# Modulated mixer block with gated convolutional feed-forward and final row norm

A Trainium2 kernel in Tile, and a series of changes to it. Each change is traced through the code, then its result is given.

The kernel carries 2,048 tokens of width 1,024 through a mixing stage, an up projection with a convolution, a down projection and a final row norm. During the mixing stage background generators on `bg_q` form the modulation vectors: `ada_block` stores two gate rows in `g_d`, and `w_down_ops` multiplies `w_down` by the second row and stores the result in `wd_d`. The up projection forms seven block products per unit on the tensor engine; `after` combines them, and `put_m` stores the result in `m_d`. The down projection also uses seven block products, `q` = 0 to 6, each summed over `NJ` = 11 steps into eight PSUM banks; `evict`, `odd_sum` and the closures on `side` gather them with the rows of `xn_d` into `even` (first 1,024 tokens) and `odd` (the rest). Tile supplies the semaphores and hands out the slots of each tag, while `pin` and `Kept` hold chosen instructions in program order.

## The inputs

The reference program's inputs, by name, type and shape:

~~~text
x: float32 [1, 2048, 1024]
c: float32 [1, 1024]
ctx: float32 [1, 256, 1024]
c_ctx: float32 [1024]
w_ada: float32 [1, 1024, 6144]
b_ada: float32 [1, 6144]
norm_mix: float32 [1, 1024]
norm_ffn: float32 [1, 1024]
w_in: float32 [1, 1024, 3584]
lb_logits_fwd: float32 [1, 512]
lb_logits_bwd: float32 [1, 512]
hg_norm: float32 [1, 512]
sgu_norm_g: float32 [1, 512]
sgu_norm_b: float32 [1, 512]
w_spatial: float32 [1, 4, 128, 128]
b_spatial: float32 [1, 4, 128]
w_out: float32 [1, 1024, 1024]
w_up: float32 [1, 1024, 5632]
conv_w: float32 [1, 3, 3, 2816]
conv_b: float32 [1, 2816]
w_down: float32 [1, 2816, 1024]
norm_final: float32 [1024]
~~~

## The kernel

This version passes the check below. Parts that the changes do not touch are left out, as marked.

~~~python
from contextlib import ExitStack, nullcontext
import numpy as np
import concourse.bass as bass
from concourse import mybir
from concourse.masks import make_identity
from concourse._compat import with_exitstack
F32 = mybir.dt.float32
F32R = mybir.dt.float32r
BF16 = mybir.dt.bfloat16
U8 = mybir.dt.uint8
AF = mybir.ActivationFunctionType
ALU = mybir.AluOpType
PSUM = bass.MemoryType.PSUM
DRAM = bass.MemoryType.DRAM
P = 128
D = 1024
NK = D // P
SEQ = 2048
TH = SEQ // 2
NCH = TH // P
CTX = 256
HW = 512
NH = 4
FF = 2816
NF = FF // P
GW = 64
RH = TH // GW
EPS = 1e-6
LV = [1, 2, 4, 8, 16, 32, 64]
AL = 512
def level_masks():
# ... lines 32 to 38 left out
    return np.ascontiguousarray(np.stack(m, 1).reshape(P, 8 * P).astype(np.float32))
def view(t, off, dims):
    return bass.AP(t.tensor, t.offset + off, [list(t.ap[0])] + [list(d) for d in dims])
class Tensor:
    def __init__(self, engine):
        self.engine, self.t = engine, 0.0
# ... lines 45 to 50 left out
    def transpose(self, out, in_, identity):
        self.t += 0.109
        return self.engine.transpose(out, in_, identity)
class Kept:
    def __init__(self, engine, pin):
        self.engine, self.pin = engine, pin
    def __getattr__(self, name):
        f = getattr(self.engine, name)
        return lambda *a, **kw: self.pin(f(*a, **kw))
@with_exitstack
def tile_trunk(ctx, tc, x, c, cx, c_ctx, w_ada, b_ada, norm_mix, norm_ffn, w_in, hg_norm, sgu_g, sgu_b,
               w_sp, b_sp, w_out, w_up, conv_w, conv_b, w_down, norm_final, masks, out):
    nc = tc.nc
    V, S, G, T = nc.vector, nc.scalar, nc.gpsimd, Tensor(nc.tensor)
    ld = nc.sync.dma_start
    st = nc.sync.dma_start
    pin = tc.keep_in_program_order
    x = x[0]
    w_ada, w_in, w_out, w_up, w_down = w_ada[0], w_in[0], w_out[0], w_up[0], w_down[0]
    cst = ctx.enter_context(tc.tile_pool(name="cst", bufs=1))
    dr = ctx.enter_context(tc.tile_pool(name="dr", bufs=1, space=DRAM))
    ident = cst.tile([P, P], F32, name="ident")
    make_identity(nc, ident)
    ones = cst.tile([P, P], F32, name="ones")
    G.memset(ones, 1.0)
    vec = cst.tile([P, 50], F32, name="vec")
    taps = cst.tile([P, 9 * NF], F32, name="taps")
    mhalf = cst.tile([P, 8], F32, name="mhalf")
    G.memset(mhalf, -0.5)
    nmix, nffn, hgn, sgg, sgb, cvb = (vec[:, 0:8], vec[:, 8:16], vec[:, 16:20], vec[:, 20:24], vec[:, 24:28], vec[:, 28:50])
    a1 = cst.tile([P, 2, 8], F32, name="a1")
    s1 = cst.tile([P, 2, 8], F32, name="s1")
    a2 = cst.tile([P, 8], F32, name="a2")
    s2 = cst.tile([P, 8], F32, name="s2")
    cs2 = cst.tile([P, 8, 2], F32, name="cs2")
    g_d = dr.tile([2, D], F32, name="g_d")
    oT_d = [dr.tile([P, NK, TH], F32, name=f"oT{hh}") for hh in range(2)]
    xh_d = dr.tile([P, NK, TH], F32, name="xh_d")
    xl_d = dr.tile([P, NK, TH], F32, name="xl_d")
    wo_d = dr.tile([P, NK, 2, D], F32, name="wo_d")
    wd_d = [dr.tile([P, 2, D], F32, name=f"wd{j}") for j in range(NF // 2)]
    xn_d = [dr.tile([P, D], F32, name=f"xn{i}") for i in range(2 * NCH)]
    def rstd(pool, ss, n, scale, bias=EPS, keep=lambda i: i, out=None):
        r = pool.tile([P, 8], F32, tag="rs", name="rs")
        keep(G.tensor_scalar(out=r[:, :n], in0=ss, scalar1=scale, scalar2=bias, op0=ALU.mult, op1=ALU.add))
        r2 = pool.tile([P, 8], F32, tag="rs2", name="rs2") if out is None else out
        G.tensor_tensor(out=r2[:, :n], in0=r[:, :n], in1=mhalf[:, :n], op=ALU.pow)
        return r2
    def split(hi, lo, raw, eng=None, keep=lambda i: i):
        keep(S.copy(hi, raw))
        (eng or G).tensor_sub(lo, raw, hi.bitcast(F32))
    def mm3(ps, lhi, llo, rhi, rlo, first, last):
        T.matmul(ps, lhi, rhi, start=first, stop=False)
        T.matmul(ps, lhi, rlo, start=False, stop=False)
        T.matmul(ps, llo, rhi, start=False, stop=last)
    class Pump:
        def __init__(self):
            self.tasks, self.soon, self.at = [], [], 0.0
        def add(self, g):
            self.tasks.append(g)
        def later(self, fn, wait):
            self.soon.append((T.t + wait, fn))
        def step(self):
            while self.tasks:
                try:
                    wait = next(self.tasks[0])
                except StopIteration:
                    self.tasks.pop(0)
                    continue
                self.at = T.t + wait
# ... lines 121 to 128 left out
        def drain(self):
            while self.tasks:
                self.step()
        def flush(self):
            while self.soon:
                todo, self.soon = self.soon, []
                for _, fn in todo:
                    fn()
    hg_q, bg_q = Pump(), Pump()
    def slot():
        hg_q.slot()
        bg_q.slot()
    es1, esh, esk, esw = ExitStack(), ExitStack(), ExitStack(), ExitStack()
    with es1:
        ps = es1.enter_context(tc.tile_pool(name="ps1", bufs=1, space=PSUM, reuse_waits="tile"))
        p1 = es1.enter_context(tc.tile_pool(name="p1", bufs=1, reuse_waits="tile"))
        pm = es1.enter_context(tc.tile_pool(name="pm", bufs=1, reuse_waits="tile"))
        pk = esk.enter_context(tc.tile_pool(name="pk", bufs=1, side="right", reuse_waits="tile"))
        ph = esh.enter_context(tc.tile_pool(name="ph", bufs=1, side="right", reuse_waits="tile"))
        wa = [p1.tile([P, NK, TH], F32, tag=t, name="wa", align_bytes=AL) for t in ("xl", "xh")]
        wsT = pm.tile([P, NH, P], F32, name="wsT")
        rh = pm.tile([P, NH, P], F32, name="rh")
        msk = pm.tile([P, 8, P], U8, name="msk")
        hf = [pm.tile([P, P], F32, name=f"hf{h}") for h in range(NH)]
        hb = [pm.tile([P, P], F32, name=f"hb{h}") for h in range(NH)]
        tb0 = [pm.tile([P, NCH], F32, name=f"tb0_{h}") for h in range(NH)]
        def bank(tag):
            return ps.tile([P, 512], F32, tag=tag, name=tag, bufs={"pj": 3, "sc": 2, "mi": 3}[tag])
        def raw_tile():
            return p1.tile([P, D], F32, tag="raw", name="raw", bufs=3)
        w_raw, w_free = {}, [0, 1]
        def load_raw(key):
            raw = raw_tile().rearrange("p (k c) -> p k c", c=P)
            ld(raw, w_in[:, key[0]:key[0] + P].rearrange("(k p) c -> p k c", p=P))
            w_raw[key] = raw
        def split_w(key):
# ... lines 165 to 167 left out
            hi = p1.tile([P, NK, P], F32R, tag=f"whi{at}", name="whi", align_bytes=AL)
            lo = p1.tile([P, NK, P], F32R, tag=f"wlo{at}", name="wlo", align_bytes=AL)
            split(hi, lo, raw, V)
            return hi, lo, at
        def x_sums():
            return pm.tile([P, 8], F32, tag="xss", name="xss", bufs=2)
        def x_square(xs, ss, i0=0, keep=pin):
            for i, xt in enumerate(xs):
                jk = pm.tile([P, D], BF16, tag="acc", name="xjk")
                keep(S.activation(jk, xt, AF.Square, accum_out=ss[:, i0 + i:i0 + i + 1]))
        def x_scale(xs, ss, keep=pin):
            r = rstd(pm, ss[:, :len(xs)], len(xs), 1.0 / D, keep=keep)
            for i, xt in enumerate(xs):
                keep(V.tensor_scalar(out=xt, in0=xt, scalar1=r[:, i:i + 1], scalar2=None, op0=ALU.mult))
        def x_mod(pt, which, k, hi, lo, n, eng):
            fl = pm.tile([P, 512], F32, tag="sig", name="xfl", bufs=2)
            V.tensor_scalar(out=fl[:, :n], in0=pt, scalar1=a1[:, which, k:k + 1], scalar2=s1[:, which, k:k + 1],
                            op0=ALU.mult, op1=ALU.add)
            split(hi, lo, fl[:, :n], eng)
        def rows_of(src, t0, n):
            return [src[(t0 + i) * P:(t0 + i + 1) * P, :] for i in range(n)]
        cc = pm.tile([P, 2, 8], F32, name="cc")
        ld(cc[:, 0, :], c[0].rearrange("(p k) -> p k", k=8))
        ld(cc[:, 1, :], c_ctx.rearrange("(p k) -> p k", k=8))
        sg = pm.tile([P, 2, 8], F32, name="sg")
# ... lines 193 to 196 left out
        acc = ph.tile([P, 2, 512], F32, tag="qs", name="acc")
        G.memset(acc, 0.0)
        def load_ada(g, qs=(0, 1)):
            for q in (qs,) if isinstance(qs, int) else qs:
                t = wa[g // 2][:, 4 * (g % 2) + 2 * q:4 * (g % 2) + 2 * q + 2, :]
                wts[g, q] = t.rearrange("p a (b e) -> p (a b) e", e=512)
                ld(wts[g, q], wv[:, 4 * q:4 * q + 4, g * 512:(g + 1) * 512])
        bc = pm.tile([P, 16], F32, name="bc")
        def ada_products(g, k0, k1):
            if k0 == 0:
                pa[g] = bank("pj")
            for k in range(k0, k1):
                T.matmul(pa[g][:2, :], cs2[:, k, :], wts[g, k // 4][:, k % 4, :], start=(k == 0), stop=(k == 7))
        def ada_rows(g, tag):
            rows[g] = pm.tile([2, 512], F32, tag=tag, name="rows", bufs=2)
            S.copy(rows[g], pa.pop(g)[:2, :])
        def ada_columns(g):
            o = 128 + 16 * g
            for j in range(4):
                T.transpose(small[:, o + 2 * j:o + 2 * j + 2], rows[g][:, j * P:(j + 1) * P], ident[:2, :2])
            put_ada(g, small[:, o:o + 8].rearrange("p (j w) -> p w j", w=2), 0, 2)
        def ada_sums(w, k0, k1):
            for k in range(k0, k1):
                V.scalar_tensor_tensor(out=acc[:, w, :], in0=wts[1, k // 4][:, k % 4, :], scalar=cs2[:, k, w:w + 1],
                                       in1=acc[:, w, :], op0=ALU.mult, op1=ALU.add)
        def ada_ones(w, to, o):
            for j in range(4):
                T.matmul(to[:, o + 2 * j:o + 2 * j + 2], acc[:, w, j * P:(j + 1) * P], ones[:, :2], start=True, stop=True)
            put_ada(1, to[:, o:o + 8].rearrange("p (j u) -> p u j", u=2)[:, :1, :], w, w + 1)
# ... lines 226 to 231 left out
        chl = pk.tile([P, NK, CTX], F32R, tag="F", name="ch", align_bytes=AL)
        cll = ph.tile([P, NK, CTX], F32R, tag="Q", name="cl", align_bytes=AL)
        def ctx_mod(k):
            pt = pct[k // 2][:, (k % 2) * 256:(k % 2) * 256 + 256]
            sc, sh = a1[:, 1, k:k + 1], s1[:, 1, k:k + 1]
            fl = pm.tile([P, 512], F32, tag="sig", name="xfl", bufs=2)
# ... lines 238 to 245 left out
        def ctx_products(c, ks):
            hi, lo, _ = nxt[c, CTX]
            pj = opened[c, CTX]
            for k in ks:
                mm3(pj[:, :CTX], hi[:, k, :], lo[:, k, :], chl[:, k, :], cll[:, k, :], k == 0, False)
        xg = [ph.tile([P, D], F32, tag=t, name="xg", bufs=2) for t in ("vt", "vt", "sgt", "sgt")]
        x_rows = [x[i * P:(i + 1) * P, :] for i in range(2 * NCH)]
        with tc.manual_schedule():
# ... lines 254 to 256 left out
            vr = pm.tile([66, P], F32, tag="gu", name="vr", bufs=2)
# ... lines 258 to 311 left out
        xl = p1.tile([P, NK, TH], F32R, tag="xl", name="xl", align_bytes=AL)
        xh = p1.tile([P, NK, TH], F32R, tag="xh", name="xh", align_bytes=AL)
# ... lines 314 to 323 left out
        def x_start():
            xk = [pk.tile([P, 2, D], F32, tag="K", name="xk", bufs=2, align_bytes=AL) for i in range(2)]
# ... lines 326 to 343 left out
        def x_second():
            xk = pk.tile([P, 2, D], F32, tag="K", name="xk2", bufs=2, align_bytes=AL)
            sp = pk.tile([P, 4, 512], F32R, tag="K", name="sp", bufs=2, align_bytes=AL)
# ... lines 347 to 370 left out
        def misc():
            for l in range(0, 8, 4):
                mf = pm.tile([P, 4, P], F32, tag="gu", name="mf", bufs=2)
# ... lines 374 to 376 left out
            wsr = pm.tile([P, NH, P], F32, tag="nt", name="wsr", bufs=2)
            ld(wsr, w_sp[0].rearrange("h p q -> p h q"))
            bsb = pm.tile([P, NH, P], F32, tag="nt", name="bsb", bufs=2)
# ... lines 380 to 393 left out
        def conv_taps():
            cw = conv_w[0].rearrange("a b (f p) -> (a b f) p", p=P)
            for i in range(2):
                tr = pm.tile([99, P], F32, tag="nt", name="tr", bufs=2)
                ld(tr, cw[i * 99:(i + 1) * 99, :])
                yield 5.0
                pv = bank("mi")
                T.transpose(pv[:, :99], tr, ident[:99, :99])
                V.tensor_copy(taps[:, i * 99:(i + 1) * 99], pv[:, :99])
# ... lines 403 to 414 left out
        def next_tot(tot, W, B):
            nb = W // B
            od = B in (1, 4, 16, 64)
            t2 = ph.tile([P, 2 * (W // (2 if od else 4))], F32, tag=f"T{int(od)}", name="tot")
            t2 = t2[:, :nb].rearrange("p (d n) -> p d n", d=2)
            pin(V.tensor_mul(t2, tot[:, :, 0::2], tot[:, :, 1::2]))
            return t2
        def run_banks(banks, peek=None):
            keys = [(b[0], b[2]) for b in banks]
            tail = [(peek, 512)] if peek is not None else []
            for i, (col, n0, n, sink, pre) in enumerate(banks):
# ... lines 426 to 447 left out
                if keys[i] not in keys[i + 1:]:
                    w_free.append(nxt.pop(keys[i])[2])
        def tile_banks(col, sink, W=TH, pre=None):
            return [(col, n0, min(512, W), sink, pre if n0 == 0 else None) for n0 in range(0, W, 512)]
        def sink_gate(F, K, d_t, d_k):
            def f(n0, n, pj):
                S.activation(F[:, d_t, n0:n0 + n], pj, AF.Sigmoid)
                S.activation(K[:, d_k, n0:n0 + n], pj, AF.Sigmoid, scale=-1.0)
            return f
        def sink_gate_x(F, K, d_t, d_k):
            def f(n0, n, pj):
                S.activation(F[:, d_t, n0:n0 + n], pj, AF.Sigmoid)
                if d_k == 0:
                    o = view(K, n0, [[TH + 1, 2], [2, n // 2]])
                else:
                    o = view(K, n0 + TH, [[1 - TH, 2], [2, n // 2]])
                S.activation(o, pj.rearrange("p (m h) -> p h m", h=2), AF.Sigmoid, scale=-1.0)
            return f
        def level_keys(K, B, tot):
            W, nb = TH, TH // B
            K2 = pk.tile([P, 2, W], F32, tag="K", name="K2", bufs=2, align_bytes=AL)
# ... lines 469 to 485 left out
        def sink_v(vt):
            def f(n0, n, pj):
                vc = pm.tile([P, 512], F32, tag="vv", name="vv", bufs=2)
                S.copy(vc[:, :n], pj)
                def g():
                    pt = bank("mi")
                    for i in range(n // P):
                        T.transpose(pt[:, i * P:(i + 1) * P], vc[:, i * P:(i + 1) * P], ident)
                    S.copy(vt[:, n0:n0 + n], pt[:, :n])
                hg_q.later(g, 2.2)
            return f
        def ctx_state(h, F, K, vt):
# ... lines 498 to 507 left out
            kt = ph.tile([P, 512], F32, tag="on", name="ckt", bufs=2)
# ... lines 509 to 515 left out
            for d, dst in ((0, hf[h]), (1, hb[h])):
                a, b = (0, 1) if d == 0 else (1, 0)
                t = ph.tile([P, P], F32, tag="cdh", name="cdh", bufs=2)
# ... lines 519 to 522 left out
        def need(q, what):
            while what not in done:
                assert q.tasks
                q.step()
        def marked(g, what):
            yield from g
            done.add(what)
        cS = ph.tile([P, 4, CTX], F32, tag="S", name="cS")
        cf = ph.tile([P, NCH + 1, P], F32, tag="fs", name="cf")
        cb = ph.tile([P, NCH + 1, P], F32, tag="bst", name="cb")
# ... lines 533 to 550 left out
        def ctx_last():
            hg_q.add(marked(ctx_state(NH - 1, *sets[1]), ("ctx", NH - 1)))
        qb_d = [dr.tile([P, TH], F32, name=f"qb{h}") for h in range(NH)]
        op_d = [dr.tile([P, TH], F32, name=f"op{h}") for h in range(NH)]
        dh_d = [dr.tile([P, TH], F32, name=f"dh{h}") for h in range(NH)]
        sg_d = [dr.tile([P, TH], F32, name=f"sg{h}") for h in range(NH)]
        def sgu(hh, h):
# ... lines 558 to 563 left out
            def su(n0, n, pj):
                u[n0] = pm.tile([P, 512], F32, tag="gu", name="gu", bufs=2)
                S.activation(u[n0], pj, AF.Gelu)
                both(n0)
            def sv(n0, n, pj):
                gv = pm.tile([P, 512], F32, tag="vv", name="gv", bufs=2)
                S.activation(gv, pj, AF.Gelu)
                def ln():
# ... lines 572 to 574 left out
                    bs = pm.tile([P, 4, 6], F32, tag="bs", name="bs", bufs=2)
                    mv = pm.tile([P, 4, 2], F32, tag="mv", name="mv", bufs=2)
# ... lines 577 to 580 left out
                    nt = pm.tile([P, 512], F32, tag="nt", name="nt", bufs=2)
# ... lines 582 to 598 left out
        def gate_later(hh, h, g0, on, r, sg):
            at = {"key": (hh, h), "to": (hh, h, g0, on, sg), "r": r}
            gates.append(at)
            hg_q.later(lambda: o_scale(at), 4.0)
            hg_q.later(lambda: gate_now(at), 7.5)
        def o_scale(at):
            r, on = at.pop("r", None), at["to"][3]
            if r is not None:
                V.tensor_mul(on.rearrange("p (c q) -> p c q", q=P), on.rearrange("p (c q) -> p c q", q=P),
                             view(r, 0, [[1, 4], [0, P]]))
# ... lines 609 to 613 left out
        def gates_done():
            while gates:
                gate_now(gates[0])
        def o_tile():
            return ph.tile([P, 512], F32, tag="on", name="on", bufs=2)
        def o_norm(o):
            ss = ph.tile([P, 4], F32, tag="oss", name="oss", bufs=2)
            for i in range(4):
                jk = ph.tile([P, P], BF16, tag="ojk", name="ojk", bufs=2)
                S.activation(jk, o[:, i * P:(i + 1) * P], AF.Square, accum_out=ss[:, i:i + 1])
            return rstd(ph, ss, 4, 1.0 / P, out=ph.tile([P, 8], F32, tag="rk", name="rk", bufs=2))
        def o_gate(hh, h, g0, on, sg):
# ... lines 626 to 628 left out
            ot = pm.tile([P, 512], F32, tag="ot", name="ot", bufs=2)
# ... lines 630 to 645 left out
        def hg(hh, h, F, K, qs, vt, sgt):
            kd = ph.tile([P, TH], F32, tag="T1", name="kd")
            V.tensor_add(kd, K[:, 0, :], K[:, 1, :])
            Q = ph.tile([P, 2, TH], F32, tag="Q", name="Q", align_bytes=AL)
# ... lines 650 to 652 left out
            sc = ph.tile([P, NCH, P], F32, tag="S", name="sc")
# ... lines 654 to 662 left out
            for l, B in enumerate(LV):
# ... lines 664 to 679 left out
                K = level_keys(K, B, tot)
# ... lines 681 to 684 left out
            kt = pk.tile([P, 2, TH], F32, tag="K", name="kt", bufs=2, align_bytes=AL)
# ... lines 686 to 697 left out
            fs = ph.tile([P, NCH + 1, P], F32, tag="fs", name="fs")
            bs_ = ph.tile([P, NCH + 1, P], F32, tag="bst", name="bs_")
# ... lines 700 to 719 left out
            for g in range(0, NCH, 4):
# ... lines 721 to 735 left out
                else:
                    ot = pm.tile([P, 512], F32, tag="ot", name="op", bufs=2)
# ... lines 738 to 743 left out
        def wo_load(t):
            ld(t.bitcast(F32), wo_d[:, len(wo)])
            wo.append(t)
        def wo_early(tag):
            wo_load(pk.tile([P, 2, D], F32R, tag=tag, name="wo", bufs=2 if tag == "K" else 1, align_bytes=AL))
        def deferred(h):
            Qb = ph.tile([P, 2, TH], F32, tag="Q", name="Qb", align_bytes=AL)[:, 0, :]
            sgt = ph.tile([P, NCH + 1, P], F32, tag="fs", name="sgb")[:, :NCH, :].rearrange("p c t -> p (c t)")
            op = ph.tile([P, TH], F32, tag="S", name="op")
            bs_ = ph.tile([P, NCH + 1, P], F32, tag="bst", name="bs2")
# ... lines 754 to 775 left out
        def ada_block(e):
            col = 2 * D + e * 512
            acc = pm.tile([P, 512], F32, tag="acc", name="acc")
            G.memset(acc, 0.0)
            ld(acc[0:1, :], b_ada[0:1, col:col + 512])
            for k in range(0, 8, 2):
                wt = raw_tile().rearrange("p (k c) -> p k c", k=2)
                ld(wt, w_ada[:, col:col + 512].rearrange("(p k) e -> p k e", k=8)[:, k:k + 2, :])
                for i in range(2):
                    V.scalar_tensor_tensor(out=acc, in0=wt[:, i, :], scalar=cs2[:, k + i, 0:1], in1=acc,
                                           op0=ALU.mult, op1=ALU.add)
                yield 2.6
            yield 7.0
            pa = bank("mi")
            hf_ = e % 2
            if e in (0, 1, 6, 7):
                T.matmul(pa[:1, :], ones[:, :1], acc, start=True, stop=True)
                gr = pm.tile([P, 512], F32, tag="ot", name="gr", bufs=2)
                S.copy(gr[:1, :], pa[:1, :])
                st(g_d[e // 6:e // 6 + 1, hf_ * 512:hf_ * 512 + 512], gr[:1, :])
            else:
                for j in range(4):
                    T.matmul(pa[:, 2 * j:2 * j + 2], acc[:, j * P:(j + 1) * P], ones[:, :2], start=True, stop=True)
                if e in (2, 3):
                    V.tensor_copy(s2[:, hf_ * 4:hf_ * 4 + 4], pa[:, 0:8:2])
                else:
                    V.scalar_tensor_tensor(out=a2[:, hf_ * 4:hf_ * 4 + 4], in0=pa[:, 0:8:2], scalar=1.0,
                                           in1=nffn[:, hf_ * 4:hf_ * 4 + 4], op0=ALU.add, op1=ALU.mult)
            yield 0.0
        def w_out_ops():
            for k in range(NK):
                for n in range(2):
                    cl = slice(n * 512, n * 512 + 512)
                    raw = raw_tile()
                    w, g = raw[:, :512], raw[:, 512:]
                    ld(w, w_out[k * P:(k + 1) * P, cl])
                    ld(g, g_d[0:1, cl].broadcast_to([P, 512]))
                    yield 5.0
                    hi = pm.tile([P, 512], F32, tag="acc", name="wo_hi")
                    V.tensor_mul(w, w, g)
                    split(hi.bitcast(F32R), g.bitcast(F32R), w, V)
                    st(wo_d[:, k, 0, cl], hi)
                    st(wo_d[:, k, 1, cl], g)
                    yield 2.5
        def w_down_ops():
            for n in range(2):
                cl = slice(n * 512, n * 512 + 512)
                g = pm.tile([P, 512], F32, tag="acc", name="g2")
                ld(g, g_d[1:2, cl].broadcast_to([P, 512]))
                for j in range(NF // 2):
                    raw = raw_tile().rearrange("p (a c) -> p a c", a=2)
                    ld(raw, w_down[2 * j * P:2 * (j + 1) * P, cl].rearrange("(a p) c -> p a c", p=P))
                    yield 9.0
                    pin(V.tensor_mul(raw, raw, view(g, 0, [[0, 2], [1, 512]])))
                    st(wd_d[j][:, :, cl], raw)
                    yield 2.5
        def silu(dst, scale):
            def f(n0, n, pj):
                t = pm.tile([P, 512], F32, tag="sig", name="sig", bufs=2)
                S.activation(t, pj, AF.Sigmoid)
                V.scalar_tensor_tensor(out=dst[:, n0:n0 + n], in0=pj, scalar=scale, in1=t, op0=ALU.mult, op1=ALU.mult)
            return f
        def head(hh, h):
# ... lines 839 to 841 left out
            def pre_v():
# ... lines 843 to 846 left out
                t["sgt"] = ph.tile([P, TH], F32, tag="sgt", name="sgt", bufs=2)
                t["vt"] = ph.tile([P, TH], F32, tag="vt", name="vt", bufs=2)
            def pre_q():
                if prev[0] >= 0:
                    need(hg_q, (prev[0], prev[1], "diag"))
                t["qs"] = ph.tile([P, TH], F32, tag="qs", name="qs")
            def pre_g():
                if prev[0] >= 0:
                    need(hg_q, (prev[0], prev[1], "keys"))
                else:
                    need(bg_q, "x1")
                    for e in range(8):
                        bg_q.add(ada_block(e))
                    bg_q.add(w_out_ops())
                    bg_q.add(conv_taps())
                    bg_q.add(w_down_ops())
                t["F"] = pk.tile([P, 2, TH], F32, tag="F", name="F", align_bytes=AL)
                t["K"] = pk.tile([P, 2, TH], F32, tag="K", name="K", bufs=2, align_bytes=AL)
            def post():
                hg_q.add(marked(hg(hh, h, t["F"], t["K"], t["qs"], t["vt"], t["sgt"]), (hh, h, "end")))
                if hh == 1:
                    hg_q.add(deferred(h))
# ... lines 869 to 874 left out
        def sgu_banks(hh, h):
            t = {}
            def pre():
                need(bg_q, "misc")
                t["s"] = sgu(hh, h)
            cu, cv = 5 * HW + h * P, 6 * HW + h * P
            return tile_banks(cv, lambda: t["s"][1], TH, pre) + tile_banks(cu, lambda: t["s"][0])
        def with_post(banks, post):
            col, n0, n, sink, pre = banks[0]
            def both():
                post()
                if pre is not None:
                    pre()
            return [(col, n0, n, sink, both)] + banks[1:]
        front, back, nxt_post = head(0, 0)
        xa = [(front[0][0], 0, 512, front[0][3], lambda p=front[0][4]: (need(bg_q, "x0a"), p())),
              (front[1][0], 512, 512, front[1][3], lambda: need(bg_q, "x0b"))]
        parts = {"c": ctx_banks, "g": xa, "v": front[2:4], "q": front[4:6], "s": sgu_banks(0, 0), "t": sgu_banks(0, 1)}
# ... lines 893 to 899 left out
        def sgu_part(hh, h, which):
            if (hh, h) not in half_s:
                half_s[hh, h] = sgu_banks(hh, h)
            return half_s[hh, h][:2] if which == "v" else half_s[hh, h][2:]
# ... lines 904 to 930 left out
        def open_wo():
# ... lines 932 to 935 left out
            pw = esw.enter_context(tc.tile_pool(name="pw", bufs=1, side="right", reuse_waits="tile"))
            first_o.append(lambda: pw.tile([P, 2, NK, P], F32R, tag="o", name="o", align_bytes=AL))
            early = len(wo)
            def load():
                raw = raw_tile().rearrange("p (k c) -> p k c", c=P)
                ld(raw, oT_d[0][:, :, 0:P])
                for k in range(early, NK):
                    wo.append(pw.tile([P, 2, D], F32R, name=f"wo{k}", align_bytes=AL))
# ... lines 944 to 965 left out
    pb = ctx.enter_context(tc.tile_pool(name="pb", bufs=1, reuse_waits="tile"))
    px = esx.enter_context(tc.tile_pool(name="px", bufs=1, reuse_waits="tile"))
    ps2 = esp.enter_context(tc.tile_pool(name="ps2", bufs=1, space=PSUM, reuse_waits="tile"))
    NR = 4
    xah = pb.tile([P, NR, 4, 512], F32R, tag="xah", name="xah", align_bytes=AL)
    xal = pb.tile([P, NR - 1, 4, 512], F32R, tag="xal", name="xal", align_bytes=AL)
    def ubank():
        return ps2.tile([P, 512], F32, tag="up", name="up", bufs=4)
    def dbank():
        return ps2.tile([P, 2, 512], F32, tag="dn", name="dn", bufs=2)
    def a_tiles():
        return tuple(px.tile([P, 4, P], F32R, tag=w, name=w, bufs=4, align_bytes=AL) for w in ("Ah", "Al"))
    def v_tile():
        return px.tile([P, TH + GW], F32, tag="cv", name="cv", bufs=3)
    def c_tile():
        return px.tile([P, NK, P], F32R, tag="fl", name="fl", bufs=2, align_bytes=AL)
    def raw_tile2(j):
        return px.tile([P, 4, 2 * P], F32, tag=f"raw{j}", name="raw")
    class Unit:
        def __init__(self, hh, kind, p, slots):
            self.slots = slots
            self.hh, self.kind, self.f = hh, kind, 2 * p
            self.raw, self.A, self.s2 = [], {}, None
# ... lines 989 to 993 left out
        def load(self):
            for k in range(2):
                self.load_half(k)
        def prep(self, i):
# ... lines 998 to 1001 left out
            if i == 1:
                self.s2 = (c_tile()[:, :4, :].bitcast(F32) if self.slots[0] == 1 else
                           px.tile([P, 4, P], F32, tag="s1", name="s2"))
# ... lines 1005 to 1026 left out
    LOOK = 3
# ... lines 1028 to 1032 left out
    yd = [dr.tile([P, 2, 7, 4, 512], F32, name=f"yd{hh}") for hh in range(2)]
    def prep(n):
        if n < len(prods):
            prods[n][0].prep(prods[n][1])
            if n in raw_at:
                raw_at[n]()
    scaled = []
    with tc.tile_pool(name="po", bufs=1, reuse_waits="tile") as po:
        def second_norm(hh, g0, xs, ss, bank_, first, step):
# ... lines 1042 to 1046 left out
            for k in range(4):
# ... lines 1048 to 1062 left out
                hi = px.tile([P, 7, P], F32R, tag="yst", name="yst", bufs=2, align_bytes=AL)
# ... lines 1064 to 1080 left out
        def split_o(t, raw):
            o = po.tile([P, 2, NK, P], F32R, tag="o", name="o", align_bytes=AL) if t % 2 else first_o[0]()
            split(o[:, 0], o[:, 1], raw, V, pin)
            return o
        def fetch_x(t):
            xt = raw_tile2(2 if t == nt_ - 1 else 1 + 2 * (t % 2))
            ld(xt.rearrange("p a b -> p (a b)"), x[t * P:(t + 1) * P, :])
            return xt.rearrange("p a b -> p (a b)")
# ... lines 1089 to 1092 left out
        for t, (hh, g) in enumerate(tiles):
            if g % 2 == 0:
                ss = px.tile([P, 2], F32, tag="ss", name="ss", bufs=2)
# ... lines 1096 to 1122 left out
            if g % 2:
# ... lines 1124 to 1129 left out
                bg_q.add(norm)
                bg_q.at = T.t + wait
                xs = []
    esw.close()
    esk.close()
    gs_d = [dr.tile([P, 2, GW], F32, name=f"gs{f}") for f in range(NF)]
    as_d = [dr.tile([P, GW], F32, name=f"as{f}") for f in range(NF)]
    m_d = [dr.tile([P, SEQ], F32, name=f"m{f}") for f in range(NF)]
    pf = esx.enter_context(tc.tile_pool(name="pf", bufs=1, reuse_waits="tile"))
    B = [[xah[:, i] if i < NR else None, xal[:, i] if i < NR - 1 else None] for i in range(7)]
    far = [(i, w) for i in range(7) for w in range(2) if B[i][w] is None]
    yf = pf.tile([P, len(far), 4, 512], F32R, name="yf", align_bytes=AL)
    for n, (i, w) in enumerate(far):
        B[i][w] = yf[:, n]
    def load_b(hh, i, w):
        ld(B[i][w].bitcast(F32), yd[hh][:, w, i])
    for i, w in far:
        load_b(0, i, w)
    RW = GW + 2
    gp = [pf.tile([P, RH + 2, RW], F32, name=f"gp{i}") for i in range(4)]
    for i in range(4):
        V.memset(view(gp[i], 0, [[(RH + 1) * RW, 2], [1, RW]]), 0.0)
        V.memset(view(gp[i], 0, [[RW, RH + 2], [RW - 1, 2]]), 0.0)
    def g_rows(hh, f, n2):
        return view(gp[f % 4], (1 + 2 * n2) * RW + 1, [[4 * RW, 4], [RW, 2], [1, GW]])
    def v_cols(hh, f, n2):
        return view(vals[hh, f], hh * GW + n2 * P, [[2 * P, 4], [1, P]])
    vals, work, tapped = {}, [], set()
# ... lines 1158 to 1208 left out
    def need(which, key):
        while key not in which:
            if not conv_step():
                while stores:
                    stores.pop(0)[1]()
                back.pop(0)
                out_v[0] -= 1
    def put_m(hh, f):
        vt = vals[hh, f]
        def store():
            if hh == 0:
                pin(st(m_d[f][:, :TH - GW], vt[:, :TH - GW]))
                st(as_d[f], vt[:, TH - GW:TH])
            else:
                pin(st(m_d[f][:, TH - GW:], vt))
        stores.append((now[0] + 3, store))
        back.append(now[0] + 6)
    def quad(p, kind):
        return p.rearrange("p (j c) -> p j c", c=P) if kind == "a" else p.rearrange("p (j r c) -> p j r c", r=2, c=GW)
    def after(u, i, p):
        hh, f, kind = u.hh, u.f, u.kind
        if i == 0:
            t = pf.tile([P, 2 * 512], F32, tag="keep", name="keep", bufs=2)
            u.u, u.u3 = t[:, :512], t[:, 512:]
            S.copy(u.u, p)
            return
        if i == 2:
            V.tensor_add(u.u, p, u.u)
            return
        if i == 3:
            V.tensor_add(u.u3, p, u.u)
            return
        c, n2, add = {1: (0, 0, u.u), 4: (1, 1, u.u3), 5: (0, 1, u.u3), 6: (1, 0, u.u)}[i]
        if kind == "g":
            if f >= 4:
                need(tapped, (hh, f + c - 4))
            V.tensor_add(g_rows(hh, f + c, n2), quad(p, kind), quad(add, kind))
        else:
            need(vals, (hh, f + c))
            o = v_cols(hh, f + c, n2)
            if i < 5:
                if i == 4:
                    V.tensor_add(u.u, p, u.u)
                V.tensor_add(p, p, add)
                V.tensor_mul(o, quad(p, kind), o)
            else:
                V.tensor_add(add, p, add)
                G.tensor_mul(o, quad(add, kind), o)
                put_m(hh, f + c)
        if kind == "g" and i == 4:
            V.tensor_add(u.u, p, u.u)
        if kind == "g" and i == 6:
            for ff in (f, f + 1):
                if hh == 0:
                    st(gs_d[ff][:, 0, :], gp[ff % 4][:, RH, 1:GW + 1])
                else:
                    ld(gp[ff % 4][:, 0, 1:GW + 1], gs_d[ff][:, 0, :])
                work.append(conv(hh, ff, edge(hh, ff)))
    NJ = NF // 2
    def a_src(r, c, j):
        return m_d[2 * j + c][:, r * TH:(r + 1) * TH]
    def b_src(c, n, j):
        return wd_d[j][:, c, n * 512:(n + 1) * 512]
    ops = {}
    def cast(n, a, b, at, bt):
        split(*at, a, V)
        split(*bt, b, V)
        ops[n] = *at, *bt
    def down(pd, n, i, first, last):
        mh, ml, wh, wl = ops[n]
        sl = slice(i * P, (i + 1) * P)
        mm3(pd, mh[:, sl], ml[:, sl], wh, wl, first, last)
    now = [0]
    last_use = {}
# ... lines 1283 to 1285 left out
    NP = len(prods)
# ... lines 1287 to 1289 left out
        def load(n=n):
            t = raw_tile2((3, 0, 1)[n]).rearrange("p a b -> p (a b)")
            ld(t, a_src(0, 0, n))
            early[n] = t
        raw_at[pos[len(units) - u, i]] = load
    assert max(n for n, (u, i) in enumerate(prods) if i < NR) == NP - 6
    for n, (u, i) in enumerate(prods):
# ... lines 1297 to 1309 left out
        if n == 12:
            edges = px.tile([P, 7, P], F32R, tag="yst", name="edges", bufs=2, align_bytes=AL).bitcast(F32)
# ... lines 1312 to 1324 left out
        if n in (NP - 4, NP - 3, NP - 2):
            j = n - NP + 4
            if j == 0:
                mhl = pb.tile([P, 3, 2, TH], F32R, tag="xal", name="mhl", align_bytes=AL)
# ... lines 1329 to 1332 left out
    while stores:
        stores.pop(0)[1]()
    esp.close()
    ps3 = ctx.enter_context(tc.tile_pool(name="ps3", bufs=1, space=PSUM, reuse_waits="tile"))
    V = Kept(nc.vector, pin)
    def banks():
        return [ps3.tile([P, 512], F32, tag="dn", name="dn", bufs=8) for i in range(NCH)]
# ... lines 1340 to 1344 left out
    pd_ = ctx.enter_context(tc.tile_pool(name="pd", bufs=1, reuse_waits="tile"))
    sT = pb.tile([P, NR * 4 * 512], F32, tag="xah", name="sT", align_bytes=AL)
    sS = pd_.tile([P, NJ, TH], F32, tag="sS", name="sS", align_bytes=AL)
    thl = pd_.tile([P, 3, 2, 512], F32R, name="thl", align_bytes=AL)
    odd = [pd_.tile([P, 2, 512], F32, name=f"odd{i}") for i in range(NCH)]
    even = [pd_.tile([P, 2, 512], F32, name=f"even{i}") for i in range(NCH)]
    nf = pd_.tile([P, D], F32, name="nf")
    nw = [0]
    ra, rb = {}, {}
    def mr():
        return pd_.tile([P, TH], F32, tag="mr", name="mr", bufs=4)
    def wr():
        nw[0] += 1
        o = NJ * 512 + (nw[0] - 1) % 5 * 512
        return sT[:, o:o + 512]
    def sTj(j):
        return sT[:, j * 512:(j + 1) * 512]
    def get(t, src):
        pin(ld(t, src))
        return t
    def load(n):
        q, j = divmod(n, NJ)
        if q == 0:
            ra[n] = get(mr(), a_src(0, 0, j)), get(sTj(j), b_src(0, 0, j))
            get(sS[:, j, :], a_src(1, 1, j))
        elif q == 1:
            ra[n] = get(mr(), a_src(0, 1, j)), get(wr(), b_src(1, 0, j))
            rb[n] = get(mr(), a_src(1, 0, j)), get(wr(), b_src(0, 1, j))
        elif q == 2:
            ra[n] = sS[:, j, :], sTj(j)
            rb[n] = get(mr(), a_src(0, 0, j)), get(wr(), b_src(1, 1, j))
        elif q == 3:
            ra[n] = sS[:, j, :], sTj(j)
            rb[n] = get(mr(), a_src(0, 1, j)), None
        elif q == 4:
            ra[n] = get(mr(), a_src(0, 0, j)), get(wr(), b_src(1, 1, j))
            rb[n] = get(mr(), a_src(1, 0, j)), get(wr(), b_src(0, 1, j))
        elif q == 5:
            ra[n] = sS[:, j, :], get(wr(), b_src(1, 1, j))
            rb[n] = None, get(wr(), b_src(1, 0, j))
        elif q == 6:
            ra[n] = get(mr(), a_src(1, 1, j)), sTj(j)
    def slot_s(n):
        q, j = divmod(n, NJ)
        if q == 6 and j >= NJ - 4:
            return tail_s[:, j - NJ + 4, 0, :], tail_s[:, j - NJ + 4, 1, :]
        return mhl[:, n % 3, 0, :], mhl[:, n % 3, 1, :]
    def slot_t(n):
        q, j = divmod(n, NJ)
        if q == 6 and NJ - 4 <= j < NJ - 1:
            o = 8 * TH + (j - NJ + 4) * TH
            return tail[:, o:o + 512], tail[:, o + 512:o + 1024]
        return thl[:, n % 3, 0, :], thl[:, n % 3, 1, :]
    def prepare(n):
        if n >= 7 * NJ:
            return
        q, j = divmod(n, NJ)
        (a, b), (a2_, b2) = ra.pop(n), rb.pop(n, (None, None))
        if q == 4:
            V.tensor_sub(a, a, a2_)
            V.tensor_sub(b, b, b2)
        cast(n, a, b, slot_s(n), slot_t(n))
        S_, T_ = sS[:, j, :], sTj(j)
        if q == 1:
            V.tensor_add(S_, a2_, S_)
            V.tensor_sub(T_, b2, T_)
        elif q == 2:
            V.tensor_sub(S_, S_, a2_)
            V.tensor_sub(T_, b2, T_)
        elif q == 3:
            V.tensor_sub(S_, a2_, S_)
        elif q == 5:
            V.tensor_sub(T_, T_, b2)
    def square(t, ss):
        jk = pd_.tile([P, D], BF16, tag="jk", name="jk")
        S.activation(jk[:, :t.shape[-1]], t, AF.Square, accum_out=ss)
    def flat(t):
        return t.rearrange("p a b -> p (a b)")
    def root(ss, plus=D * EPS):
        a, r = (pd_.tile([P, 1], F32, tag=t, name=t, bufs=4) for t in ("ra", "rr"))
        G.tensor_scalar(out=a, in0=ss, scalar1=plus, scalar2=None, op0=ALU.add)
        G.tensor_tensor(out=r, in0=a, in1=mhalf[:, :1], op=ALU.pow)
        return r
    def row_out(ti, t, r):
        V.scalar_tensor_tensor(out=t, in0=t, scalar=r[:, 0:1], in1=nf, op0=ALU.mult, op1=ALU.mult)
        st(out[ti * P:(ti + 1) * P, :], t)
    xts, odd_ss = {}, {}
    def odd_rows(i):
        o = odd[i]
        V.tensor_add(flat(o), flat(o), xts.pop(i))
        odd_ss[i] = pd_.tile([P, 2], F32, name=f"oss{i}")
        square(o[:, 1, :], odd_ss[i][:, 1:2])
        V.tensor_scalar(out=odd_ss[i][:, 1:2], in0=odd_ss[i][:, 1:2], scalar1=D * EPS, scalar2=None, op0=ALU.add)
        if i == NCH - 1:
            V.tensor_mul(o[:, 1, :], o[:, 1, :], nf[:, 512:])
    roots = {}
    def odd_sum(i, pd):
        o, ss = odd[i], odd_ss[i]
        V.tensor_sub(o[:, 0, :], o[:, 0, :], pd)
        pin(S.activation(pd, o[:, 0, :], AF.Square, accum_out=ss[:, 0:1]))
        roots[i] = root(ss[:, 0:1], ss[:, 1:2])
    def odd_out(i):
        o, r = odd[i], roots[i]
        if i < NCH - 1:
            row_out(NCH + i, flat(o), r)
            return
        V.scalar_tensor_tensor(out=o[:, 0, :], in0=o[:, 0, :], scalar=r[:, 0:1], in1=nf[:, :512],
                               op0=ALU.mult, op1=ALU.mult)
        S.mul(o[:, 1, :], o[:, 1, :], r[:, 0:1])
        for n in (1, 0):
            st(out[(NCH + i) * P:(NCH + i + 1) * P, n * 512:n * 512 + 512], o[:, n, :])
    side = []
    def sums_behind(q, i):
        o, e = odd[i], even[i]
        if q == 1:
            side.append(lambda: V.tensor_add(e[:, 0, :], e[:, 0, :], o[:, 0, :]))
        elif q == 3:
            def f():
                V.tensor_add(e[:, 1, :], e[:, 1, :], o[:, 0, :])
                V.tensor_add(e[:, 1, :], e[:, 1, :], o[:, 1, :])
            side.append(f)
        elif q == 4:
            def f():
                V.tensor_add(o[:, 1, :], o[:, 1, :], o[:, 0, :])
                xts[i] = get(mr(), xn_d[NCH + i])
                if i > 1:
                    odd_rows(i - 2)
            side.append(f)
            if i == NCH - 1:
                side.extend([lambda: odd_rows(i - 1), lambda: odd_rows(i)])
        elif q == 5:
            def f():
                ss = pd_.tile([P, 2], F32, tag="ss", name="ss", bufs=4)
                square(flat(e), ss[:, 0:1])
                row_out(i, flat(e), root(ss[:, 0:1]))
            side.append(f)
    def evict(q, i, pd):
        o, e = odd[i], even[i]
        if q in (0, 2):
            S.copy(o[:, q // 2, :], pd)
        elif q in (1, 5):
            V.tensor_add(e[:, q // 5, :], pd, e[:, q // 5, :])
        elif q in (3, 4):
            V.tensor_add(o[:, 0, :], pd, o[:, 0, :])
        sums_behind(q, i)
    for n in range(3, 6):
        load(n)
    for j in range(3):
        get(sTj(j), b_src(0, 0, j))
        get(sS[:, j, :], a_src(1, 1, j))
    prepare(3)
    prepare(4)
    NB = 4
    for n in range(3, 7 * NJ - NB):
# ... lines 1499 to 1501 left out
        if n in range(4, 4 + NCH):
            ld(flat(even[n - 4]), xn_d[n - 4])
        if n == 2 * NJ - 3:
            ld(nf, norm_final.rearrange("(o d) -> o d", o=1).broadcast_to([P, D]))
            S.mul(nf, nf, float(D) ** 0.5)
        if n == 6 * NJ:
            tail = pd_.tile([P, NJ * TH], F32R, tag="sS", name="tail", align_bytes=AL)
# ... lines 1509 to 1521 left out
        for _ in range(1 + (q == 6)):
            if side and j < NJ - 1:
                side.pop(0)()
    assert not side
    for i in range(NCH):
        for n in range(7 * NJ - NB, 7 * NJ):
# ... lines 1528 to 1532 left out
_INS = ["x", "c", "ctx", "c_ctx", "w_ada", "b_ada", "norm_mix", "norm_ffn", "w_in", "hg_norm", "sgu_norm_g", "sgu_norm_b",
        "w_spatial", "b_spatial", "w_out", "w_up", "conv_w", "conv_b", "w_down", "norm_final"]
def kernel(**inputs):
# ... lines 1536 to 1541 left out
    args = [nc.dram_tensor(n, a.shape, mybir.dt.from_np(a.dtype), kind="ExternalInput").ap() for n, a in arrays.items()]
    out = nc.dram_tensor("out_0_dram", (1, SEQ, D), F32, kind="ExternalOutput").ap()
# ... lines 1544 to 1548 left out
~~~

## The check

Each version is built for the chip and then run in the instruction-level simulator with its race detector on. The run must end, and the outputs must be finite and agree with the reference within bounds. A version can fail by a data race (a PSUM bank conflict among them), a semaphore race, a deadlock, NaN or inf, wrong values, a read of memory that it has not written, or a refusal by the build. The simulator fills memory that was never written with NaN and refuses most reads of bytes that still belong to an earlier tile. Tile gives a tile its slot at its first write; tiles of one tag take their slots in the order in which the code first writes them, while other ready work may be reordered; a deadlock over slots is found when the kernel is built.

## Change 1, to the kernel above

~~~diff
--- before.py
+++ after.py
@@ -1268,7 +1268,7 @@
     def a_src(r, c, j):
         return m_d[2 * j + c][:, r * TH:(r + 1) * TH]
     def b_src(c, n, j):
-        return wd_d[j][:, c, n * 512:(n + 1) * 512]
+        return w_down[(2 * j + c) * P:(2 * j + c + 1) * P, n * 512:(n + 1) * 512]
     ops = {}
     def cast(n, a, b, at, bt):
         split(*at, a, V)
~~~

The change makes `b_src` return a slice of the input `w_down` in place of a slice of `wd_d[j]`. Two things are to be checked: whether the row slice of `w_down` names the same rows and columns that `wd_d[j][:, c, ...]` held, and whether every product summed into `odd` and `even` carries the gate from `g_d` before it joins the `xn_d` rows.

`w_down_ops` loads rows `2 * j * P` to `2 * (j + 1) * P` with `"(a p) c -> p a c"`, so `wd_d[j][p, c, :]` comes from row 2jP + cP + p. The new slice begins at row `(2 * j + c) * P` and takes partition p from the same row. The columns are `n * 512:(n + 1) * 512` in both. The operand therefore has the right shape and the right weights.

The gate is another matter. The printed reader of `g_d[1:2, cl]` is `w_down_ops`, whose product goes to `wd_d`, and nothing reads `wd_d` any more. Behind `b_src`, `prepare` adds, subtracts and splits operands, `evict`, `sums_behind` and `odd_sum` copy, add and subtract products, and the scalings in `row_out`, `odd_rows` and `odd_out` are by the row factor `r` and by `nf`.

So `even` and `odd` collect ungated products beside the `xn_d` rows. The gate differs from column to column and belongs to one of the two summands, so the row norm cannot restore it. All 2,048 output rows are wrong in both column halves.

Verdict: it gives wrong values.

Result: the version gave wrong values.

~~~text
output 0 (1, 2048, 1024): relative error 5.270e-01 (under 2e-2 is asked for); farthest at (0, 463, 799): 2.00348162651062 for -2.782238721847534
~~~

## Change 2, to the kernel above

~~~diff
--- before.py
+++ after.py
@@ -859,7 +859,6 @@
                         bg_q.add(ada_block(e))
                     bg_q.add(w_out_ops())
                     bg_q.add(conv_taps())
-                    bg_q.add(w_down_ops())
                 t["F"] = pk.tile([P, 2, TH], F32, tag="F", name="F", align_bytes=AL)
                 t["K"] = pk.tile([P, 2, TH], F32, tag="K", name="K", bufs=2, align_bytes=AL)
             def post():
~~~

The change stops `pre_g` from adding `w_down_ops()` to `bg_q`, while `b_src` still returns slices of `wd_d`. Two things are to be checked: whether every `need(bg_q, ...)` still finds its mark with the shorter task list, and whether each `wd_d[j]` is written before a load through `b_src` reads it.

`need` steps a queue while its name is missing from `done`, and asserts that tasks remain. A task's name enters `done` through `marked`. `w_down_ops()` was added bare and its body adds no name, and the printed waits on `bg_q` are for "misc", "x0a", "x0b" and "x1". None of them depends on the removed task, so the eight `ada_block` tasks, `w_out_ops` and `conv_taps` still run and no assertion fires.

The tiles `wd_d` are DRAM tiles made by `dr.tile`. Their one store is `st(wd_d[j][:, :, cl], raw)` inside the generator `w_down_ops`, whose body never runs when it is not queued. All 11 tiles stay unwritten, while `b_src` still returns `wd_d[j][:, c, n * 512:(n + 1) * 512]`.

The first block product, `q == 0`, takes its weights from `b_src(0, 0, j)`. For j = 0 that is 128 × 512 = 65,536 elements of `wd_d[0]`, and the simulator has filled every one with NaN. The load brings in nothing else, so the down projection starts from non-finite weights.

Verdict: it produces NaN or inf.

Result: the version produced NaN or inf.

~~~text
NonfiniteError: wd0_82 has 65536 nan elements, 100%
~~~

## Change 3, to the kernel above

~~~diff
--- before.py
+++ after.py
@@ -88,7 +88,6 @@
     xh_d = dr.tile([P, NK, TH], F32, name="xh_d")
     xl_d = dr.tile([P, NK, TH], F32, name="xl_d")
     wo_d = dr.tile([P, NK, 2, D], F32, name="wo_d")
-    wd_d = [dr.tile([P, 2, D], F32, name=f"wd{j}") for j in range(NF // 2)]
     xn_d = [dr.tile([P, D], F32, name=f"xn{i}") for i in range(2 * NCH)]
     def rstd(pool, ss, n, scale, bias=EPS, keep=lambda i: i, out=None):
         r = pool.tile([P, 8], F32, tag="rs", name="rs")
@@ -817,18 +816,6 @@
                     st(wo_d[:, k, 0, cl], hi)
                     st(wo_d[:, k, 1, cl], g)
                     yield 2.5
-        def w_down_ops():
-            for n in range(2):
-                cl = slice(n * 512, n * 512 + 512)
-                g = pm.tile([P, 512], F32, tag="acc", name="g2")
-                ld(g, g_d[1:2, cl].broadcast_to([P, 512]))
-                for j in range(NF // 2):
-                    raw = raw_tile().rearrange("p (a c) -> p a c", a=2)
-                    ld(raw, w_down[2 * j * P:2 * (j + 1) * P, cl].rearrange("(a p) c -> p a c", p=P))
-                    yield 9.0
-                    pin(V.tensor_mul(raw, raw, view(g, 0, [[0, 2], [1, 512]])))
-                    st(wd_d[j][:, :, cl], raw)
-                    yield 2.5
         def silu(dst, scale):
             def f(n0, n, pj):
                 t = pm.tile([P, 512], F32, tag="sig", name="sig", bufs=2)
@@ -859,7 +846,6 @@
                         bg_q.add(ada_block(e))
                     bg_q.add(w_out_ops())
                     bg_q.add(conv_taps())
-                    bg_q.add(w_down_ops())
                 t["F"] = pk.tile([P, 2, TH], F32, tag="F", name="F", align_bytes=AL)
                 t["K"] = pk.tile([P, 2, TH], F32, tag="K", name="K", bufs=2, align_bytes=AL)
             def post():
@@ -1268,7 +1254,7 @@
     def a_src(r, c, j):
         return m_d[2 * j + c][:, r * TH:(r + 1) * TH]
     def b_src(c, n, j):
-        return wd_d[j][:, c, n * 512:(n + 1) * 512]
+        return w_down[(2 * j + c) * P:(2 * j + c + 1) * P, n * 512:(n + 1) * 512]
     ops = {}
     def cast(n, a, b, at, bt):
         split(*at, a, V)
@@ -1349,6 +1335,8 @@
     odd = [pd_.tile([P, 2, 512], F32, name=f"odd{i}") for i in range(NCH)]
     even = [pd_.tile([P, 2, 512], F32, name=f"even{i}") for i in range(NCH)]
     nf = pd_.tile([P, D], F32, name="nf")
+    g2 = pd_.tile([P, D], F32, name="g2")
+    ld(g2, g_d[1:2, :].broadcast_to([P, D]))
     nw = [0]
     ra, rb = {}, {}
     def mr():
@@ -1415,6 +1403,7 @@
             V.tensor_sub(S_, a2_, S_)
         elif q == 5:
             V.tensor_sub(T_, T_, b2)
+            G.tensor_mul(T_, T_, g2[:, :512])
     def square(t, ss):
         jk = pd_.tile([P, D], BF16, tag="jk", name="jk")
         S.activation(jk[:, :t.shape[-1]], t, AF.Square, accum_out=ss)
@@ -1459,13 +1448,11 @@
         if q == 1:
             side.append(lambda: V.tensor_add(e[:, 0, :], e[:, 0, :], o[:, 0, :]))
         elif q == 3:
-            def f():
-                V.tensor_add(e[:, 1, :], e[:, 1, :], o[:, 0, :])
-                V.tensor_add(e[:, 1, :], e[:, 1, :], o[:, 1, :])
-            side.append(f)
+            side.append(lambda: V.tensor_add(e[:, 1, :], o[:, 0, :], o[:, 1, :]))
         elif q == 4:
             def f():
                 V.tensor_add(o[:, 1, :], o[:, 1, :], o[:, 0, :])
+                G.tensor_mul(flat(o), flat(o), g2)
                 xts[i] = get(mr(), xn_d[NCH + i])
                 if i > 1:
                     odd_rows(i - 2)
@@ -1473,7 +1460,10 @@
             if i == NCH - 1:
                 side.extend([lambda: odd_rows(i - 1), lambda: odd_rows(i)])
         elif q == 5:
+            G.tensor_mul(flat(e), flat(e), g2)
+            xt = get(mr(), xn_d[i])
             def f():
+                V.tensor_add(flat(e), flat(e), xt)
                 ss = pd_.tile([P, 2], F32, tag="ss", name="ss", bufs=4)
                 square(flat(e), ss[:, 0:1])
                 row_out(i, flat(e), root(ss[:, 0:1]))
@@ -1482,8 +1472,10 @@
         o, e = odd[i], even[i]
         if q in (0, 2):
             S.copy(o[:, q // 2, :], pd)
-        elif q in (1, 5):
-            V.tensor_add(e[:, q // 5, :], pd, e[:, q // 5, :])
+        elif q == 1:
+            S.copy(e[:, 0, :], pd)
+        elif q == 5:
+            V.tensor_add(e[:, 1, :], pd, e[:, 1, :])
         elif q in (3, 4):
             V.tensor_add(o[:, 0, :], pd, o[:, 0, :])
         sums_behind(q, i)
@@ -1499,8 +1491,6 @@
         q, j = divmod(n, NJ)
         if j == 0:
             pds = banks()
-        if n in range(4, 4 + NCH):
-            ld(flat(even[n - 4]), xn_d[n - 4])
         if n == 2 * NJ - 3:
             ld(nf, norm_final.rearrange("(o d) -> o d", o=1).broadcast_to([P, D]))
             S.mul(nf, nf, float(D) ** 0.5)
~~~

The change removes `w_down_ops` and `wd_d`, loads raw `w_down`, applies `g2` to `odd`, `even` and `T_`, and adds `xn_d` to `even` after `q == 5`. Two things are to be checked: whether every product carries the gate exactly once in each output, and whether the four `mr` slots can serve the `xt` loads and the `q == 6` loads in the pinned order.

`even` gathers raw products until the `q == 5` eviction, is multiplied by `g2` once, and receives `xt` afterwards. `odd` is multiplied at `q == 4`; the one later product, `q == 6`, joins `o[:, 0, :]` through a `T_` that carries `g2[:, :512]`. Each product carries one gate.

`sums_behind(5, i)` issues `get(mr(), xn_d[i])` at once, but the add that reads it waits on `side`. The eight evictions follow j = 10, where `j < NJ - 1` forbids a pop, so eight `xt` tiles precede every add. In `q == 6` two adds are popped at each step's end. Loads 3 to 5 and `prepare` 3 and 4 stand ahead of step 3, and up to step 67 step n loads n + 3 and prepares n + 2.

Before `prepare(69)` in step 67, only the adds of `xt` 0 and 1 are popped. With four slots, `xt` 6 must wait for one of `xt` 2 to 5. The add freeing `xt` 2 stands on the kept `V` behind `prepare(69)`'s `V.tensor_sub`. That needs load 69, made in step 66, whose `mr` tile comes behind `xt` 6. The circle closes.

Verdict: it deadlocks.

Result: the version deadlocked.

~~~text
DeadlockException: Deadlock detected!
Tile mr_19446 (needed by I-19447, InstDMACopy from kernel.py::1351) is waiting for a slot of tag 'mr' (without tag= or offset=, a tile's tag is its name) of pool 'pd' (bufs=4); all of that tag's slots are held by mr_19418, mr_19425, mr_19432, mr_19439.
If the tiles on a line above must be live at the same time, raise bufs= for their tag or give some of them another tag.
  line 1534, in kernel: with _tile.TileContext(nc) as tc:
~~~

## Change 4, to the kernel above

~~~diff
--- before.py
+++ after.py
@@ -1229,27 +1229,25 @@
         hh, f, kind = u.hh, u.f, u.kind
         if i == 0:
             t = pf.tile([P, 2 * 512], F32, tag="keep", name="keep", bufs=2)
-            u.u, u.u3 = t[:, :512], t[:, 512:]
-            S.copy(u.u, p)
+            u.u, u.u2 = t[:, :512], t[:, 512:]
+        if i in (0, 2, 3):
+            S.copy(u.u2 if i == 2 else u.u, p)
             return
-        if i == 2:
-            V.tensor_add(u.u, p, u.u)
-            return
-        if i == 3:
-            V.tensor_add(u.u3, p, u.u)
-            return
-        c, n2, add = {1: (0, 0, u.u), 4: (1, 1, u.u3), 5: (0, 1, u.u3), 6: (1, 0, u.u)}[i]
+        c, n2, add = {1: (0, 0, u.u), 4: (1, 1, u.u), 5: (0, 1, None), 6: (1, 0, u.u2)}[i]
         if kind == "g":
             if f >= 4:
                 need(tapped, (hh, f + c - 4))
-            V.tensor_add(g_rows(hh, f + c, n2), quad(p, kind), quad(add, kind))
+            o = g_rows(hh, f + c, n2)
+            if i == 5:
+                S.copy(o, quad(p, kind))
+            else:
+                V.tensor_add(o, quad(p, kind), quad(add, kind))
         else:
             need(vals, (hh, f + c))
             o = v_cols(hh, f + c, n2)
-            if i < 5:
-                if i == 4:
-                    V.tensor_add(u.u, p, u.u)
+            if i == 1:
                 V.tensor_add(p, p, add)
+            if i in (1, 5):
                 V.tensor_mul(o, quad(p, kind), o)
             else:
                 V.tensor_add(add, p, add)
~~~

The change rewrites `after` so that products 0, 2 and 3 are copied into `u.u` or `u.u2`, and products 4, 5 and 6 are combined with different addends. Two things are to be checked: whether each output block still receives the sum of all the products it needs, and whether `put_m` runs once for `f` and once for `f + 1`, after both column halves are written.

Call the products M0 to M6. The old `after` formed M0 + M1, M0 + M2 + M3 + M4, M0 + M2 + M3 + M5 and M0 + M2 + M4 + M6. The new one forms M0 + M1, M3 + M4, M5 alone and M2 + M6. The diff leaves `Unit.prep` alone, so the products are the same and three of the four blocks lose terms. Those blocks are finite, only wrong.

For kind "a", `put_m(hh, f + c)` sits in the branch that `i in (1, 5)` now skips. Products 1 and 5 have c = 0; products 4 and 6 have c = 1. So `put_m` runs twice for `f + 1` and never for `f`.

Since f = 2p, `m_d[f]` and `as_d[f]` stay unwritten for every even f: `put_m`'s `store` is their printed writer. `as_d` carries the first pass's last 64 columns into the second pass, whose value tile has `GW` extra columns in front. `as_d[0]` is 128 × 64 = 8,192 NaNs, needed in the second pass before the down projection takes up `m_d[0]` and before any output is compared.

Verdict: it produces NaN or inf.

Result: the version produced NaN or inf.

~~~text
NonfiniteError: as0_9994 has 8192 nan elements, 100%
~~~

## Change 5, to the kernel above

~~~diff
--- before.py
+++ after.py
@@ -817,18 +817,6 @@
                     st(wo_d[:, k, 0, cl], hi)
                     st(wo_d[:, k, 1, cl], g)
                     yield 2.5
-        def w_down_ops():
-            for n in range(2):
-                cl = slice(n * 512, n * 512 + 512)
-                g = pm.tile([P, 512], F32, tag="acc", name="g2")
-                ld(g, g_d[1:2, cl].broadcast_to([P, 512]))
-                for j in range(NF // 2):
-                    raw = raw_tile().rearrange("p (a c) -> p a c", a=2)
-                    ld(raw, w_down[2 * j * P:2 * (j + 1) * P, cl].rearrange("(a p) c -> p a c", p=P))
-                    yield 9.0
-                    pin(V.tensor_mul(raw, raw, view(g, 0, [[0, 2], [1, 512]])))
-                    st(wd_d[j][:, :, cl], raw)
-                    yield 2.5
         def silu(dst, scale):
             def f(n0, n, pj):
                 t = pm.tile([P, 512], F32, tag="sig", name="sig", bufs=2)
@@ -859,7 +847,6 @@
                         bg_q.add(ada_block(e))
                     bg_q.add(w_out_ops())
                     bg_q.add(conv_taps())
-                    bg_q.add(w_down_ops())
                 t["F"] = pk.tile([P, 2, TH], F32, tag="F", name="F", align_bytes=AL)
                 t["K"] = pk.tile([P, 2, TH], F32, tag="K", name="K", bufs=2, align_bytes=AL)
             def post():
@@ -1268,7 +1255,7 @@
     def a_src(r, c, j):
         return m_d[2 * j + c][:, r * TH:(r + 1) * TH]
     def b_src(c, n, j):
-        return wd_d[j][:, c, n * 512:(n + 1) * 512]
+        return w_down[(2 * j + c) * P:(2 * j + c + 1) * P, n * 512:(n + 1) * 512]
     ops = {}
     def cast(n, a, b, at, bt):
         split(*at, a, V)
@@ -1349,6 +1336,8 @@
     odd = [pd_.tile([P, 2, 512], F32, name=f"odd{i}") for i in range(NCH)]
     even = [pd_.tile([P, 2, 512], F32, name=f"even{i}") for i in range(NCH)]
     nf = pd_.tile([P, D], F32, name="nf")
+    g2 = pd_.tile([P, D], F32, name="g2")
+    ld(g2, g_d[1:2, :].broadcast_to([P, D]))
     nw = [0]
     ra, rb = {}, {}
     def mr():
@@ -1403,6 +1392,8 @@
         if q == 4:
             V.tensor_sub(a, a, a2_)
             V.tensor_sub(b, b, b2)
+        if q == 5:
+            G.tensor_mul(b, b, g2[:, 512:])
         cast(n, a, b, slot_s(n), slot_t(n))
         S_, T_ = sS[:, j, :], sTj(j)
         if q == 1:
@@ -1415,6 +1406,7 @@
             V.tensor_sub(S_, a2_, S_)
         elif q == 5:
             V.tensor_sub(T_, T_, b2)
+            G.tensor_mul(T_, T_, g2[:, :512])
     def square(t, ss):
         jk = pd_.tile([P, D], BF16, tag="jk", name="jk")
         S.activation(jk[:, :t.shape[-1]], t, AF.Square, accum_out=ss)
@@ -1429,9 +1421,10 @@
         V.scalar_tensor_tensor(out=t, in0=t, scalar=r[:, 0:1], in1=nf, op0=ALU.mult, op1=ALU.mult)
         st(out[ti * P:(ti + 1) * P, :], t)
     xts, odd_ss = {}, {}
-    def odd_rows(i):
-        o = odd[i]
-        V.tensor_add(flat(o), flat(o), xts.pop(i))
+    def rows_x(i):
+        o, (xo, xe) = odd[i], xts.pop(i)
+        V.tensor_add(flat(even[i]), flat(even[i]), xe)
+        V.tensor_add(flat(o), flat(o), xo)
         odd_ss[i] = pd_.tile([P, 2], F32, name=f"oss{i}")
         square(o[:, 1, :], odd_ss[i][:, 1:2])
         V.tensor_scalar(out=odd_ss[i][:, 1:2], in0=odd_ss[i][:, 1:2], scalar1=D * EPS, scalar2=None, op0=ALU.add)
@@ -1460,18 +1453,19 @@
             side.append(lambda: V.tensor_add(e[:, 0, :], e[:, 0, :], o[:, 0, :]))
         elif q == 3:
             def f():
-                V.tensor_add(e[:, 1, :], e[:, 1, :], o[:, 0, :])
-                V.tensor_add(e[:, 1, :], e[:, 1, :], o[:, 1, :])
+                V.tensor_add(e[:, 1, :], o[:, 0, :], o[:, 1, :])
+                G.tensor_mul(flat(e), flat(e), g2)
             side.append(f)
         elif q == 4:
             def f():
                 V.tensor_add(o[:, 1, :], o[:, 1, :], o[:, 0, :])
-                xts[i] = get(mr(), xn_d[NCH + i])
-                if i > 1:
-                    odd_rows(i - 2)
+                G.tensor_mul(flat(o), flat(o), g2)
+                xts[i] = get(mr(), xn_d[NCH + i]), get(mr(), xn_d[i])
+                if i:
+                    rows_x(i - 1)
             side.append(f)
             if i == NCH - 1:
-                side.extend([lambda: odd_rows(i - 1), lambda: odd_rows(i)])
+                side.append(lambda: rows_x(i))
         elif q == 5:
             def f():
                 ss = pd_.tile([P, 2], F32, tag="ss", name="ss", bufs=4)
@@ -1482,8 +1476,10 @@
         o, e = odd[i], even[i]
         if q in (0, 2):
             S.copy(o[:, q // 2, :], pd)
-        elif q in (1, 5):
-            V.tensor_add(e[:, q // 5, :], pd, e[:, q // 5, :])
+        elif q == 1:
+            S.copy(e[:, 0, :], pd)
+        elif q == 5:
+            V.tensor_add(e[:, 1, :], pd, e[:, 1, :])
         elif q in (3, 4):
             V.tensor_add(o[:, 0, :], pd, o[:, 0, :])
         sums_behind(q, i)
@@ -1499,8 +1495,6 @@
         q, j = divmod(n, NJ)
         if j == 0:
             pds = banks()
-        if n in range(4, 4 + NCH):
-            ld(flat(even[n - 4]), xn_d[n - 4])
         if n == 2 * NJ - 3:
             ld(nf, norm_final.rearrange("(o d) -> o d", o=1).broadcast_to([P, D]))
             S.mul(nf, nf, float(D) ** 0.5)
~~~

The change drops `w_down_ops`, loads raw `w_down`, applies `g2` to `even`, `odd` and two weight operands, and adds both `xn_d` rows in `rows_x`. Two things are to be checked: whether every product carries the gate exactly once and the `xn_d` rows none, and whether four `mr` slots suffice for the two rows each `q == 4` step holds until the next `rows_x`.

`b_src` now gives raw rows. The `q == 3` closure sets `e[:, 1, :]` to `o[:, 0, :]` plus `o[:, 1, :]`, then multiplies all of `e` by `g2`; `e[:, 0, :]` already holds products 0 and 1. Product 5 joins only `e[:, 1, :]`, later, and its weights get `G.tensor_mul(b, b, g2[:, 512:])` before `cast`. `odd` is multiplied in the `q == 4` closure, after products 0, 2, 3 and 4 are in. Product 6 joins only `o[:, 0, :]`, through `T_` times `g2[:, :512]`; `b2` there is raw, so nothing is gated twice. `rows_x` adds `xe` and `xo` behind these multiplications, so the `xn_d` rows carry no gate.

The `q == 4` closures are popped during the `q == 5` steps, behind `prepare(54)`, which uses the last `mr` tiles of `q == 4`, and `load` at `q == 5` takes nothing from `mr`. Closure i loads two rows while `xts[i - 1]` holds two: four slots. `rows_x(i - 1)` then frees two, ahead of closure i + 1 in code order. The last `rows_x` is the ninth entry, popped at j = 8. Load 66, the first of `q == 6`, is made in that step (step 63) and takes one of the two slots that `rows_x(6)` freed. No load waits on a later add.

Verdict: it passes the check.

Result: the version passed the check.

## Change 6, on top of change 5

~~~diff
--- before.py
+++ after.py
@@ -88,7 +88,6 @@
     xh_d = dr.tile([P, NK, TH], F32, name="xh_d")
     xl_d = dr.tile([P, NK, TH], F32, name="xl_d")
     wo_d = dr.tile([P, NK, 2, D], F32, name="wo_d")
-    wd_d = [dr.tile([P, 2, D], F32, name=f"wd{j}") for j in range(NF // 2)]
     xn_d = [dr.tile([P, D], F32, name=f"xn{i}") for i in range(2 * NCH)]
     def rstd(pool, ss, n, scale, bias=EPS, keep=lambda i: i, out=None):
         r = pool.tile([P, 8], F32, tag="rs", name="rs")
@@ -1453,8 +1452,8 @@
             side.append(lambda: V.tensor_add(e[:, 0, :], e[:, 0, :], o[:, 0, :]))
         elif q == 3:
             def f():
-                V.tensor_add(e[:, 1, :], o[:, 0, :], o[:, 1, :])
-                G.tensor_mul(flat(e), flat(e), g2)
+                V.tensor_add(e[:, 1, :], e[:, 1, :], o[:, 0, :])
+                V.tensor_add(e[:, 1, :], e[:, 1, :], o[:, 1, :])
             side.append(f)
         elif q == 4:
             def f():
~~~

The change deletes the `wd_d` declaration and makes the `q == 3` step add `o[:, 0, :]` and `o[:, 1, :]` to `e[:, 1, :]` in turn, without the multiplication of `e` by `g2`. Two things are to be checked: whether `e[:, 1, :]` is written before the first of these additions reads it, and whether the products in `e` carry the gate before `rows_x` adds `xe`.

In the version it starts from, nothing loads `xn_d` straight into `even`. Its first writers are `S.copy(e[:, 0, :], pd)` and the closure of `q == 1`, which fill the first half only, and then the `q == 3` closure, whose `V.tensor_add(e[:, 1, :], o[:, 0, :], o[:, 1, :])` was the first write of the second half. The new closure begins with `V.tensor_add(e[:, 1, :], e[:, 1, :], o[:, 0, :])`, which reads that half before anything has written it. The eviction of `q == 5` and `rows_x` come later.

The large tiles of `pd_` take 149,504 bytes beside `pb`'s 57,344, almost all of the 208 KiB that the Trainium skill's SBUF page calls usable. So `pd_` lies where the up projection's pools stood, and the unwritten half of `even[0]` still belongs to a tile of that stage such as `yf`. The first closure, i = 0, is refused.

The missing `G.tensor_mul(flat(e), flat(e), g2)` is a second fault: products 0 to 3 would enter `even` ungated. It shows only in the output, so the read comes first. Nothing still names `wd_d`.

Verdict: it reads memory that it has not written, or goes out of bounds.

Result: the version read memory that it had not written, or went out of bounds.

~~~text
RuntimeError: Attempt to read data for sbuf tensor even0_17117 (id: 2038) accessed memory that's potentially conflicting with
  - yf_9938 (line 1127, id: 1176)
~~~
